# A change to a kernel

A Trainium2 kernel in raw Bass for eight cores. Each change is traced through the code before it is run; then its result is given, and at the end why.

## The inputs

From the reference program:

~~~python
D_MODEL = 1024
BATCH = 16
SEQ = 256
DEPTH = 1
DEC_BATCH = 2
DEC_SEQ = 1024
PAST_LEN = 256
GRID_W = 64
HEAD_DIM = 64
H_A = 8
H_B = 8
KV_B = 2
G_B = H_B // KV_B
W_A = H_A * HEAD_DIM
W_B = H_B * HEAD_DIM
KV_W_B = KV_B * HEAD_DIM
MIX_WIDTH = W_A + W_B
IN_WIDTH = 3 * W_A + W_B + 2 * KV_W_B
NA_ROWS = 8
NA_COLS = 16
SWA_WINDOW = 128
BLOCK = 128
D_FF = 2816
ROPE_THETA = 10000.0
EPS = 1e-6
NEG_INF = -1e30
def setup_inputs(seed: int = 0) -> dict:
    key = jax.random.key(seed)
    ks = jax.random.split(key, 24)
    nrm = lambda k, shape, s: jax.random.normal(k, shape, jnp.float32) * s
    gain = lambda k, shape: 1.0 + 0.01 * jax.random.normal(k, shape, jnp.float32)
    return {
        'x_prompt': nrm(ks[0], (BATCH, SEQ, D_MODEL), 1.0),
        'x_sample': nrm(ks[1], (DEC_BATCH, DEC_SEQ, D_MODEL), 1.0),
        'cache_a_k': nrm(ks[2], (DEC_BATCH, DEPTH, PAST_LEN, H_A, HEAD_DIM), 1.0),
        'cache_a_v': nrm(ks[3], (DEC_BATCH, DEPTH, PAST_LEN, H_A, HEAD_DIM), 1.0),
        'cache_b_k': nrm(ks[4], (DEC_BATCH, DEPTH, PAST_LEN, KV_B, HEAD_DIM), 1.0),
        'cache_b_v': nrm(ks[5], (DEC_BATCH, DEPTH, PAST_LEN, KV_B, HEAD_DIM), 1.0),
        'c': nrm(ks[6], (DEC_BATCH, D_MODEL), 1.0),
        'c_ctx': nrm(ks[7], (D_MODEL,), 1.0),
        'w_mod': nrm(ks[8], (DEPTH, D_MODEL, 6 * D_MODEL), 0.5 * D_MODEL ** -0.5),
        'b_mod': nrm(ks[9], (DEPTH, 6 * D_MODEL), 0.01),
        'g_mix_pre': gain(ks[10], (DEPTH, D_MODEL)),
        'g_mix_post': gain(ks[11], (DEPTH, D_MODEL)),
        'g_ffn_pre': gain(ks[12], (DEPTH, D_MODEL)),
        'g_ffn_post': gain(ks[13], (DEPTH, D_MODEL)),
        'w_in': nrm(ks[14], (DEPTH, D_MODEL, IN_WIDTH), D_MODEL ** -0.5),
        'rpb_a': nrm(ks[15], (DEPTH, H_A, 2 * NA_ROWS - 1, 2 * NA_COLS - 1), 0.1),
        'sink_b': nrm(ks[16], (DEPTH, KV_B, G_B), 0.5),
        'g_grp_a': gain(ks[17], (DEPTH, W_A)),
        'g_grp_b': gain(ks[18], (DEPTH, W_B)),
        'w_out': nrm(ks[19], (DEPTH, MIX_WIDTH, D_MODEL), MIX_WIDTH ** -0.5),
        'w_up': nrm(ks[20], (DEPTH, D_MODEL, 2 * D_FF), D_MODEL ** -0.5),
        'conv_w': nrm(ks[21], (DEPTH, 3, 2 * D_FF), 3 ** -0.5),
        'conv_b': nrm(ks[22], (DEPTH, 2 * D_FF), 0.01),
        'w_down': nrm(ks[23], (DEPTH, D_FF, D_MODEL), D_FF ** -0.5),
    }
~~~

## The kernel

This version passes the check below. Parts that the changes do not touch are left out, as marked.

~~~python
import numpy as np
import concourse.bass as bass
import concourse.mybir as mybir
from concourse.bass_utils import run_bass_kernel_spmd
F32 = mybir.dt.float32
BF16 = mybir.dt.bfloat16
AF = mybir.ActivationFunctionType
ALU = mybir.AluOpType
EPS = 1e-6
NEG = -30000.0
D = 1024
NW = 768
NO = 258
NKB = 514
DFF = 2816
NPAIR = 22
NWU = 14
NH2 = 772
HBW = 1161
SWW = 774
IN_SPECS = [
    ("xp", [512, D]), ("xw", [NW, D]), ("xh", [2, D]),
    ("ckt", [128, 5, 256]), ("cv", [128, 2, 640]),
    ("cst", [128, 304]), ("w_mod", [12, 128, 4096]), ("gateb", [2, 2, 2048]),
    ("w_a", [3, D, 512]), ("w_qb", [D, 512]), ("w_kv", [D, 256]),
    ("w_out", [128, 8 * D]), ("w_up", [NPAIR, 128, 2048]), ("w_down", [11, 128, 2048]),
    ("nabias", [4, 128, 2 * HBW]), ("swmask", [128, SWW]), ("ropeq", [128, 2 * NO]), ("ropek", [128, 2 * NKB]),
    ("ident", [128, 128]),
]
OUT_SPECS = [
# ... lines 31 to 34 left out
class Sem:
    def __init__(self, nc, name, plan):
        self.h = nc.alloc_semaphore(name)
        self.name = name
        self.plan = plan
        self.n = 0
    def tick(self, key, n=1):
        self.n += n
        self.plan[(self.name, key)] = self.n
        return n
    def at(self, key):
        return self.plan[(self.name, key)] if self.plan["full"] else self.plan.get((self.name, key), 1)
class Eng:
    def __init__(self, e):
        self.e = e
        self.seen = {}
    def wait_ge(self, sem, key):
        v = sem.at(key)
        if self.seen.get(sem.name, 0) < v:
            self.e.wait_ge(sem.h, v)
            self.seen[sem.name] = v
class Arena:
    def __init__(self, nc, lo, hi):
        self.nc, self.pos, self.hi = nc, lo, hi
    def take(self, name, shape, dtype, align=32):
        size = int(np.prod(shape[1:])) * mybir.dt.size(dtype)
        t = self.nc.alloc_sbuf_tensor_at(name, list(shape), dtype, offset=self.pos)
        self.pos += (size + align - 1) // align * align
        assert self.pos <= self.hi, (name, self.pos, self.hi)
        return t
def h2col(t):
    return 128 * t + t // 2 + (1 if t >= 4 else 0)
PAIRS_O = [4, 5, 6, 7, 0, 1, 2, 3]
UNITS_O = [(i, part) for i in PAIRS_O for part in (("c0", "c1", "b1", "b2") if i >= 4 else ("c0", "c1", "u1", "u2", "u3"))]
NUP = 16
def oa_segs(part):
    return {
        "c0": (258, [("C", 0, 0, 258, 0)]),
        "c1": (258, [("C", 1, 0, 258, 0)]),
        "u1": (452, [("W", 0, 0, 129, 0), ("W", 1, 0, 257, 129), ("W", 5, 193, 258, 386), ("W", 5, 0, 1, 451)]),
        "u2": (451, [("W", 2, 0, 258, 0), ("W", 4, 65, 258, 258)]),
        "u3": (258, [("W", 3, 0, 258, 0)]),
        "b1": (388, [("B", 0, 0, 129, 0), ("B", 1, 0, 257, 129), ("X", 0, 0, 258, 386)]),
        "b2": (386, [("B", 2, 1, 258, 0), ("B", 3, 129, 258, 257)]),
    }[part]
def unit_of(u):
    return (u // 8, u % 8, None) if u < NUP else (2,) + UNITS_O[u - NUP]
def first_of_pair(u):
    return u < NUP or unit_of(u)[2] == "c0"
def last_of_pair(u):
    return u < NUP or unit_of(u)[2] in ("b2", "u3")
def pair_no(u):
    return u if u < NUP else NUP + PAIRS_O.index(unit_of(u)[1])
def group_no(n):
    return n // 4
def attn(lo, hi):
    out, late = [], []
    for u in range(lo, hi + 2):
        st = []
        if u < hi:
            st.append(("qk", u))
        if u - 2 >= lo:
            st.append(("pv", u - 2))
            if last_of_pair(u - 2):
                n = pair_no(u - 2)
                st.append(("fin", n))
                if n % 4 == 3:
                    late.append((len(out) + 1, ("gn", n // 4)))
        st += [x for k, x in late if k == len(out)]
        out.append(st)
    out.append([x for k, x in late if k == len(out)])
    return out
def schedule():
    s = [("ns", 0), ("ns", 1), ("tp", 0), ("ns", 2), ("tp", 1), ("ns", 3), ("tp", 2), ("tp", 3)]
    s += [("cm", 2), ("cm", 3), ("cm", 0), ("cm", 1), ("mod", 0)]
    s += [("K", t) for t in range(4)] + [("kv", t) for t in range(4)]
    for c in range(4):
        s += [("qa", c), ("KT", c)]
    for k in range(8):
        s += [("ns", 4 + k)] if k < 6 else []
        s += [("V", k) if k < 4 else ("qb", k - 4)]
        s += [("tp", 3 + k)] if 1 <= k < 7 else []
    s += [("mod", 1)]
    wp = [("qaO", c) for c in range(4)] + [("kaW", c, g) for c in range(4) for g in range(2)]
    wp += [("gt", 4), ("gt", 5)]
    wp += [("qbO", c) for c in range(4)] + [("kbW", 0), ("kbW", 1), ("vbW",), ("vx",)] + [("vaW", t) for t in range(6)]
    pa = attn(0, NUP)
    done = 0
    for k, st in enumerate(pa):
        s += st
        upto = (k + 1) * len(wp) // len(pa)
        s += wp[done:upto]
        done = upto
    fill = [[("wo", 0, 0)], [("wo", 0, 1), ("cm", 6)], [("wo", 1, 0), ("ns", 10)], [("wo", 1, 1), ("cm", 7), ("t2", 0)],
            [("wo", 2, 0), ("ns", 11)], [("wo", 2, 1), ("t2", 1), ("cm", 8)], [("cm", 9), ("wo", 3, 0), ("ns", 12)],
            [("wo", 3, 1), ("t2", 2), ("mod2",)]]
    n = 0
    for st in attn(NUP, NUP + len(UNITS_O)):
        for x in st:
            s.append(x)
            if x[0] == "fin":
                s += fill[n]
                n += 1
    s += [("ns", 13), ("gt", 10), ("gt", 11), ("t2", 3), ("m2P",)]
    s += [("wo", 6, 0), ("wo", 6, 1), ("wo", 4, 0), ("wo", 4, 1), ("ns", 14), ("wo", 5, 0), ("wo", 5, 1), ("ns", 15)]
    s += [("up", 0), ("t2", 6), ("up", 1), ("ns", 16), ("t2", 4), ("up", 2), ("t2", 5), ("m2O",)]
    return s
SCHED = schedule()
UP_PP = [3, 0, 1, 2]
def bank_table():
    banks, before, owner = {}, {}, {}
    tn = pn = sn = an = 0
    for st in SCHED:
        k = st[0]
        if k in ("ns", "mod", "mod2", "m2P", "m2O", "fin"):
            continue
        if k == "cm" and st[1] < 4:
            b = (st[1] % 2,)
        elif k in ("tp", "KT"):
            b = (2 + tn % 2,)
            tn += 1
        elif k in ("K", "kv", "qa", "V", "qb"):
            b = (4 + pn % 4,)
            pn += 1
        elif k in ("qk", "gn"):
# ... lines 160 to 182 left out
        before[st] = prev
    return banks, before, owner
BANKS, BEFORE, LAST_OWNER = bank_table()
def evict_table():
    ev, n = {}, 0
    for st in SCHED:
# ... lines 189 to 192 left out
        elif k in ("qaO", "kaW", "vbW", "vx", "vaW"):
# ... lines 194 to 198 left out
EV = evict_table()
ROPES = [st for st in SCHED if st[0] in ("qbO", "kbW")]
Y_OF_NORM = {10: 0, 11: 1, 12: 2, 13: 3, 14: 6, 15: 4, 16: 5}
NORM_OF_Y = {y: i for i, y in Y_OF_NORM.items()}
def emit(nc, plan):
    di = {n: nc.dram_tensor(n, list(sh), F32, kind="ExternalInput") for n, sh in IN_SPECS}
    do = {n: nc.dram_tensor(n, list(sh), F32, kind="ExternalOutput") for n, sh in OUT_SPECS}
    pp = [nc.alloc_psum_tensor("pp%d" % i, [128, 1024], F32) for i in range(4)]
    ps = [pp[i // 2].ap()[:, 512 * (i % 2):512 * (i % 2) + 512] for i in range(8)]
    psb = [pp[i // 2].ap().bitcast(BF16)[:, 1024 * (i % 2):1024 * (i % 2) + 1024] for i in range(8)]
    pe, act, dve, pool, sp = Eng(nc.tensor), Eng(nc.scalar), Eng(nc.vector), Eng(nc.gpsimd), Eng(nc.sync)
    def sem(name):
        return Sem(nc, name, plan)
    pe_tp, pe_cm, pe_pj, pe_qk, pe_pv, pe_gn, pe_wo, pe_up, pe_down = (
        sem("pe_" + x) for x in ("tp", "cm", "pj", "qk", "pv", "gn", "wo", "up", "down"))
    act_norm, act_ev, act_attn, act_y, act_ffn = (sem("act_" + x) for x in ("norm", "ev", "attn", "y", "ffn"))
    dve_norm, dve_ev, dve_attn, dve_y, dve_ffn = (sem("dve_" + x) for x in ("norm", "ev", "attn", "y", "ffn"))
    pool_cast, pool_rope, pool_sq, pool_a = (sem("pool_" + x) for x in ("cast", "rope", "sq", "a"))
    l_id, l_cst, l_rope, l_ckv, l_swm, l_wo, l_wd, l_xh = (sem("l_" + x) for x in ("id", "cst", "rope", "ckv", "swm", "wo", "wd", "xh"))
    l_xp = [sem("l_xp%d" % i) for i in range(4)]
    l_xw = [sem("l_xw%d" % i) for i in range(6)]
    l_wm = [sem("l_wm%d" % i) for i in range(4)]
    l_w = {k: sem("l_w" + k) for k in ("ka", "qa", "va", "kv", "qb")}
# ... lines 222 to 228 left out
    cst = keep.take("cst_s", [128, 304], F32)
# ... lines 230 to 235 left out
    AB = keep.take("AB", [128, 2, 2, 16], F32)
# ... lines 237 to 244 left out
    w_s = {}
    for k in ("qa", "ka"):
        w_s[k] = r1.take("w" + k, [128, 8, 512], BF16)
    w_s["kv"] = r1.take("wkv", [128, 8, 256], BF16)
    for k in ("qb", "va"):
        w_s[k] = r1.take("w" + k, [128, 8, 512], BF16)
    hT_P = r1.take("hT_P", [128, 8, 512], BF16)
    hT_W = r1.take("hT_W", [128, 8, NW], BF16)
# ... lines 253 to 259 left out
    QT_O = q.take("QT_O", [128, 8, NO], BF16)
    KT_W = q.take("KT_W", [128, 4, NW], BF16)
    KB_W = q.take("KB_W", [128, NKB], BF16, 64)
    V_W = q.take("V_W", [128, 6, 512], BF16)
    V_B = q.take("V_B", [128, 512], BF16)
    V_X = q.take("V_X", [128, 128], BF16)
    KT_C = q.take("KT_C", [128, 5, 256], BF16)
    V_C = q.take("V_C", [128, 2, 640], BF16)
# ... lines 268 to 270 left out
    PT = [a.take("PT%d" % i, [128, 2, 512], BF16) for i in range(4)]
    k_lo = a.pos
    OT = [a.take("OT%d" % i, [128, 4, NO], F32) for i in range(2)]
# ... lines 274 to 281 left out
    wm = [a.take("wm%d" % i, [128, 8, 512], BF16) for i in range(2)]
# ... lines 283 to 303 left out
    QT_P = p_.take("QT_P", [128, 8, 512], BF16)
    KT_P = p_.take("KT_P", [128, 5, 512], BF16)
    V_P = p_.take("V_P", [128, 4, 640], BF16)
# ... lines 307 to 311 left out
    HB = [hb_.take("HB%d" % i, [128, 2, HBW], BF16) for i in range(2)]
# ... lines 313 to 317 left out
    SWM = sw_.take("SWM", [128, SWW], BF16)
# ... lines 319 to 333 left out
    def norm_rows(i):
        if i < 4:
            return xP[:, i, :], 128
        if i < 10:
            t = i - 4
            return (xO[:, t - 2, :] if t in (2, 3) else xws[t if t < 2 else t - 2][:]), 128
        return y_rows(Y_OF_NORM[i])[0:2]
    def y_rows(y):
        if y < 4:
            return xP[:, y, :], 128, 0
        if y < 6:
            return xO[:, y - 4, :], 128, 1
        return xH[0:2, :], 2, 1
    wup_v = di["w_up"].ap()
    MOD_SLOT = {2: 0, 3: 1, 0: 2, 1: 3}
    def mod_slot(jc):
        return MOD_SLOT[jc] if jc < 4 else jc % 2
    def tensor_program():
        def bank_free(st):
            for p in BEFORE.get(st, []):
# ... lines 354 to 356 left out
                elif k in ("qbO", "kbW"):
                    pe.wait_ge(dve_ev, p)
                elif k == "qk":
                    pe.wait_ge(act_attn, ("exp", p[1]))
# ... lines 361 to 371 left out
        def transposes(st, i):
            p = norm_rows(i)[1]
            pe.wait_ge(l_id, "all")
            pe.wait_ge(dve_norm, ("xn", i))
            for kc in range(8):
                ins = pe.e.transpose(out=psb[BANKS[st][0]][:, kc * 128:kc * 128 + p], in_=xn[i % 2][0:p, kc * 128:(kc + 1) * 128], identity=identb[0:p, 0:p])
            ins.then_inc(pe_tp.h, pe_tp.tick(st))
        def contract(pb, lhsT, rhs, first=None):
            for kc in range(8):
                if first is not None:
                    pe.wait_ge(first[kc], (first[8], kc))
                ins = pe.e.matmul(pb, lhsT=lhsT(kc), rhs=rhs(kc), start=(kc == 0), stop=(kc == 7))
            return ins
        def project(st):
            k = st[0]
            pb = ps[BANKS[st][0]]
            if k in ("K", "kv", "V", "qa", "qb"):
                piece = {"K": "ka", "kv": "kv", "V": "va", "qa": "qa", "qb": "qb"}[k]
                w = w_s[piece]
                pe.wait_ge(l_w[piece], "all")
                ts = slice(st[1] * 128, (st[1] + 1) * 128)
                if k in ("qa", "qb"):
                    ins = contract(pb[:, 0:512], lambda kc: w[:, kc, ts], lambda kc: hT_P[:, kc, :])
                else:
                    n = 256 if k == "kv" else 512
                    first = [dve_norm] * 8 + ["hP"] if st == ("K", 0) else None
                    ins = contract(pb[:, 0:n], lambda kc: hT_P[:, kc, ts], lambda kc: w[:, kc, 0:n], first)
            elif k == "KT":
                pe.wait_ge(pool_cast, ("kv", st[1]))
                for c in range(5):
                    ins = pe.e.transpose(out=psb[BANKS[st][0]][:, c * 128:(c + 1) * 128], in_=kbf[st[1]][:, c * 128:(c + 1) * 128], identity=identb[:])
            elif k in ("qaO", "qbO"):
                w = w_s[k[0:2]]
                cs = slice(st[1] * 128, (st[1] + 1) * 128)
                first = [act_norm if kc % 2 else dve_norm for kc in range(8)] + ["hW"] if st == ("qaO", 0) else None
                ins = contract(pb[:, 0:NO], lambda kc: w[:, kc, cs], lambda kc: hT_W[:, kc, 255:513], first)
            elif k == "kaW":
                cs, g0 = slice(st[1] * 128, (st[1] + 1) * 128), 384 * st[2]
                ins = contract(pb[:, 0:384], lambda kc: w_s["ka"][:, kc, cs], lambda kc: hT_W[:, kc, g0:g0 + 384])
            elif k == "kbW":
                g0 = 127 + 257 * st[1]
                ins = contract(pb[:, 0:257], lambda kc: w_s["kv"][:, kc, 0:128], lambda kc: hT_W[:, kc, g0:g0 + 257])
# ... lines 414 to 423 left out
        def condition(st):
            jc = st[1]
            pe.wait_ge(act_norm, "sT")
            pe.wait_ge(l_wm[mod_slot(jc)], jc)
            for ct in range(4):
                o = (jc % 2) * 8 + ct * 2
                for kc in range(8):
                    ins = pe.e.matmul(ps[BANKS[st][0]][:, o:o + 2], lhsT=wm[mod_slot(jc)][:, kc, ct * 128:(ct + 1) * 128], rhs=sT[:, kc, :],
                                      start=(kc == 0), stop=(kc == 7))
            ins.then_inc(pe_cm.h, pe_cm.tick(st))
        def gate(st):
            jc = st[1]
            pe.wait_ge(l_wm[mod_slot(jc)], jc)
            for kc in range(8):
                ins = pe.e.matmul(ps[BANKS[st][0]][0:2, :], lhsT=sT[:, kc, :], rhs=wm[mod_slot(jc)][:, kc, :], start=(kc == 0), stop=(kc == 7))
            ins.then_inc(pe_cm.h, pe_cm.tick(st))
# ... lines 440 to 534 left out
        def up_part(u, lo, hi):
            g, gv = u // 2, u % 2
            pu = pp[UP_PP[u % 4]]
            for kc in range(8):
                ins = pe.e.matmul(pu[:, lo:hi], lhsT=wu[g % NWU][:, kc, gv, :], rhs=h2T[:, kc, lo:hi], start=(kc == 0), stop=(kc == 7))
            return ins
        for st in SCHED:
# ... lines 542 to 605 left out
    def y_banks(y):
        if y < 7:
            return [ps[BANKS[("wo", y, hf)][0]] for hf in range(2)]
        b = 2 * UP_PP[(y - 7) % 4]
        return [ps[b], ps[b + 1]]
    def evict(eng, st, scaled, plain):
        k = st[0]
        pb = ps[BANKS[st][0]]
        pbt = psb[BANKS[st][0]]
        if k in ("tp", "t2"):
            eng.wait_ge(pe_tp, st)
        else:
            eng.wait_ge(pe_pj, st)
        if k in ("K", "kv", "V"):
            w = 256 if k == "kv" else 512
            return plain({"K": stg_k, "kv": stg_kv, "V": stg_v}[k][:, st[1], :], pb[:, 0:w])
        if k == "qa":
            return scaled(QT_P[:, st[1], :], pb[:, :])
        if k == "qb":
            return scaled(QT_P[:, 4 + st[1], :], pb[:, :])
        if k == "KT":
            return plain(KT_P[:, :, st[1] * 128:(st[1] + 1) * 128], pbt[:, 0:640].rearrange("p (c n) -> p c n", c=5))
        if k == "tp":
            i = st[1]
            dst, c0 = (hT_P, 128 * i) if i < 4 else (hT_W, 128 * (i - 4))
            return plain(dst[:, :, c0:c0 + 128], pbt[:, :].rearrange("p (c n) -> p c n", c=8))
        if k == "t2":
            src = pbt[:, :].rearrange("p (c n) -> p c n", c=8)
            if st[1] == 6:
                return plain(h2T[:, :, 514:NH2:257], src[:, :, 0:2])
            c0 = h2col(st[1])
            return plain(h2T[:, :, c0:c0 + 128], src)
        if k == "qaO":
            return scaled(QT_O[:, st[1], :], pb[:, 0:NO])
        if k == "kaW":
            return plain(KT_W[:, st[1], 384 * st[2]:384 * st[2] + 384], pb[:, 0:384])
        if k == "vaW":
            return plain(V_W[:, st[1], :], pb[:, :])
        if k == "vbW":
            return plain(V_B[:], pb[:, :])
        return plain(V_X[0:2, :], pb[0:2, 0:128])
    def scalar_program():
        def scaled(o, i):
            return act.e.activation(out=o, in_=i, func=AF.Copy, scale=0.125)
        def plain(o, i):
            return act.e.activation(out=o, in_=i, func=AF.Copy)
        def norm_stats(i):
            rows_, p = norm_rows(i)
            sm = smN[0:p, i % 4, :]
            if i < 4:
                act.wait_ge(l_xp[i], "in")
            elif i < 10:
                act.wait_ge(l_xw[i - 4], "in")
            else:
                act.wait_ge(dve_y, ("x", Y_OF_NORM[i], 1))
            if i >= 4:
                act.wait_ge(dve_norm, ("xn", i - 4))
            if i < 10:
                act.e.activation(out=junk[0:p, :], in_=rows_, func=AF.Square, accum_out=sm[:, 0:1]).then_inc(act_norm.h, act_norm.tick(("ssq", i)))
                act.wait_ge(dve_norm, "eps")
                act.wait_ge(act_norm, ("ssq", i))
            else:
                act.wait_ge(dve_norm, ("ssq", i))
            act.e.activation(out=sm[:, 1:2], in_=sm[:, 0:1], func=AF.Ln, scale=1.0 / D, bias=epsb[0:p, 0:1]).then_inc(act_norm.h, act_norm.tick(("ln", i)))
            act.wait_ge(act_norm, ("ln", i))
            act.e.activation(out=sm[:, 1:2], in_=sm[:, 1:2], func=AF.Exp, scale=-0.5).then_inc(act_norm.h, act_norm.tick(("rstd", i)))
        def post_stats(y, hf, pe_sem, junk_):
            _, p, _ = y_rows(y) if y < 7 else (None, 128, None)
# ... lines 674 to 682 left out
            act.wait_ge(act_y, ("ysq", y, 1))
            act.e.activation(out=sm[:, 3:4], in_=sm[:, 1:2], func=AF.Ln, scale=1.0 / D, bias=sm[:, 2:3]).then_inc(act_y.h, act_y.tick(("yln", y)))
            act.wait_ge(act_y, ("yln", y))
            act.e.activation(out=sm[:, 3:4], in_=sm[:, 3:4], func=AF.Exp, scale=-0.5).then_inc(act_y.h, act_y.tick(("yrs", y)))
        act.wait_ge(l_cst, "all")
        act.e.activation(out=sT[:], in_=condT, func=AF.Silu).then_inc(act_norm.h, act_norm.tick("sT"))
        act.e.activation(out=esT[:], in_=sinkT, func=AF.Exp).then_inc(act_norm.h, act_norm.tick("es"))
        for st in SCHED:
            k = st[0]
            if st == ("K", 0):
                act.wait_ge(l_w["ka"], "all")
                for t in range(6):
                    act.e.dma_start(out=xO[:, t - 2, :] if t in (2, 3) else xws[t if t < 2 else t - 2][:],
                                    in_=di["xw"].ap()[t * 128:(t + 1) * 128, :]).then_inc(l_xw[t].h, l_xw[t].tick("in", 16))
            if k == "ns":
                norm_stats(st[1])
            elif EV.get(st) == "act":
                evict(act, st, scaled, plain).then_inc(act_ev.h, act_ev.tick(st))
            elif k == "mod" and st[1] == 1:
                act.wait_ge(dve_norm, "AB0")
                for t in range(4, 10):
                    act.wait_ge(act_ev if EV[("tp", t)] == "act" else dve_ev, ("tp", t))
                for kc in range(1, 8, 2):
                    act.e.activation(out=hT_W[:, kc, :], in_=hT_W[:, kc, :], func=AF.Identity, bias=AB[:, 0, 1, 2 * kc + 1:2 * kc + 2],
                                     scale=AB[:, 0, 0, 2 * kc + 1:2 * kc + 2]).then_inc(act_norm.h, act_norm.tick(("hW", kc)))
            elif k == "qk":
                u = st[1]
                width = 512 if u < NUP else oa_segs(unit_of(u)[2])[0]
# ... lines 711 to 713 left out
                src = pp[BANKS[st][0] // 2].ap().rearrange("p (h n) -> p h n", h=2)[:, :, 0:width]
                act.e.activation(out=PT[u % 4][:, :, 0:width], in_=src, func=AF.Exp).then_inc(act_attn.h, act_attn.tick(("exp", u)))
            elif k == "fin":
                n = st[1]
# ... lines 718 to 721 left out
                else:
                    act.wait_ge(pe_pv, max(u for u in range(NUP, NUP + len(UNITS_O)) if pair_no(u) == n))
                    sums = ps[5][:, 0:NO]
                w = 256 if n < NUP else NO
                R = Rb[n % 2][:, 0:w]
# ... lines 727 to 748 left out
        for g in range(NPAIR):
            for gv in range(2):
# ... lines 751 to 754 left out
                act.e.activation(out=ta[g % 2][gv][:], in_=pp[UP_PP[u % 4]][:, 0:NH2], func=AF.Identity, bias=cbT[:, ch:ch + 1],
                                 scale=cwT[:, ch, 1:2]).then_inc(act_ffn.h, act_ffn.tick(("mid", u)))
            act.wait_ge(dve_ffn, ("taps", 2 * g))
            act.e.activation(out=ta[g % 2][0][:], in_=ta[g % 2][0][:], func=AF.Silu).then_inc(act_ffn.h, act_ffn.tick(("silu", g)))
        for d in range(6):
            for hf in range(2):
                post_stats(7 + d, hf, pe_down, fyjunk)
    PRIOR = {4: 0, 5: 1, 6: 2, 7: 3, 8: 4, 9: 5, 10: 6, 11: 7, 12: 8}
    def vector_program():
        def scaled(o, i):
            return dve.e.tensor_scalar_mul(out=o, in0=i, scalar1=0.125)
        def plain(o, i):
            return dve.e.tensor_copy(out=o, in_=i)
        def norm_scale(i):
            rows_, p = norm_rows(i)
            if i >= 10:
                dve.wait_ge(pool_rope, "end")
                dve.wait_ge(dve_y, ("x", Y_OF_NORM[i], 1))
                dve.wait_ge(act_norm, ("rstd", i - 4))
                dve.e.scalar_tensor_tensor(out=junk[0:p, :], in0=rows_, scalar=1.0, in1=rows_, op0=ALU.mult, op1=ALU.mult,
                                           accum_out=smN[0:p, i % 4, 0:1]).then_inc(dve_norm.h, dve_norm.tick(("ssq", i)))
            dve.wait_ge(act_norm, ("rstd", i))
            if i >= 2:
                dve.wait_ge(pe_tp, ("tp", i - 2) if i - 2 < 10 else ("t2", Y_OF_NORM[i - 2]))
            dve.e.tensor_scalar_mul(out=xn[i % 2][0:p, :], in0=rows_, scalar1=smN[0:p, i % 4, 1:2]).then_inc(dve_norm.h, dve_norm.tick(("xn", i)))
        def modulate(dst, w, kc, rr):
            return dve.e.tensor_scalar(out=dst, in0=dst, scalar1=AB[:, w, 0, 2 * kc + rr:2 * kc + rr + 1],
                                       scalar2=AB[:, w, 1, 2 * kc + rr:2 * kc + rr + 1], op0=ALU.mult, op1=ALU.add)
        def scales(w):
            dve.wait_ge(dve_norm, ("cm", 6 * w + 3))
            dve.e.scalar_tensor_tensor(out=AB[:, w, 0, :], in0=AB[:, w, 0, :], scalar=1.0, in1=gcol[:, w, :],
                                       op0=ALU.add, op1=ALU.mult).then_inc(dve_norm.h, dve_norm.tick("AB%d" % w))
        def post_norm(y, hf, yt):
            rows_, p, rr = y_rows(y) if y < 7 else (y_rows(y - 7)[0], 128, 0 if y < 11 else 1)
# ... lines 789 to 813 left out
        for st in SCHED:
# ... lines 815 to 817 left out
            elif EV.get(st) == "dve":
                if k == "vx":
                    dve.wait_ge(dve_norm, "eps")
                evict(dve, st, scaled, plain).then_inc(dve_ev.h, dve_ev.tick(st))
            elif k == "cm":
                jc = st[1]
                w, ab = jc // 6, 0 if jc % 6 >= 2 else 1
                o = (jc % 2) * 8
                dve.wait_ge(l_cst, "all")
                dve.wait_ge(pe_cm, st)
                dve.e.tensor_tensor(out=AB[:, w, ab, o:o + 8], in0=ps[BANKS[st][0]][:, o:o + 8], in1=bcol[:, w, ab, o:o + 8],
# ... lines 829 to 831 left out
            elif k == "mod":
                if st[1] == 0:
                    dve.wait_ge(dve_norm, ("cm", 1))
                    dve.wait_ge(dve_norm, "AB0")
                    for t in range(4):
                        dve.wait_ge(act_ev if EV[("tp", t)] == "act" else dve_ev, ("tp", t))
                    for kc in range(8):
                        modulate(hT_P[:, kc, :], 0, kc, 0).then_inc(dve_norm.h, dve_norm.tick(("hP", kc)))
                else:
                    for t in range(4, 10):
                        dve.wait_ge(act_ev if EV[("tp", t)] == "act" else dve_ev, ("tp", t))
                    for kc in range(0, 8, 2):
                        modulate(hT_W[:, kc, :], 0, kc, 1).then_inc(dve_norm.h, dve_norm.tick(("hW", kc)))
            elif k == "gt":
                jc = st[1]
                w, hf = jc // 6, jc % 2
                dve.wait_ge(l_bg[w], "all")
                dve.wait_ge(pe_cm, st)
                dve.e.tensor_tensor(out=bg[w][:, hf, 0, :], in0=ps[BANKS[st][0]][0:2, :], in1=bg[w][:, hf, 0, :],
                                    op=ALU.add).then_inc(dve_norm.h, dve_norm.tick(st))
                dve.wait_ge(dve_norm, st)
                dve.e.tensor_tensor(out=bg[w][:, hf, 0, :], in0=bg[w][:, hf, 0, :], in1=bg[w][:, hf, 1, :],
                                    op=ALU.mult).then_inc(dve_norm.h, dve_norm.tick(("gate", jc)))
            elif k in ("qbO", "kbW"):
                r = ROPES.index(st)
                w = NO if k == "qbO" else 257
                t0, t1 = rtmp[2 * (r % 2)][:, 0:w], rtmp[2 * (r % 2) + 1][:, 0:w]
                pb = ps[BANKS[st][0]][:, 0:w]
                dve.wait_ge(l_rope, "all")
                if r == 0:
                    dve.wait_ge(s_kv, "all")
                    dve.wait_ge(pool_cast, ("kv", 3))
                if r >= 2:
                    dve.wait_ge(pool_rope, r - 2)
# ... lines 866 to 930 left out
    def gpsimd_program():
        def load_mod(jc):
            slot = mod_slot(jc)
            pool.e.dma_start(out=wm[slot][:].rearrange("p k n -> p (k n)"), in_=di["w_mod"].ap()[jc]).then_inc(l_wm[slot].h, l_wm[slot].tick(jc, 16))
        def load_w(k, src):
            pool.e.dma_start(out=w_s[k][:], in_=src.rearrange("(k p) n -> p k n", p=128)).then_inc(l_w[k].h, l_w[k].tick("all", 16))
        def load_hb(i):
            pool.e.dma_start(out=HB[i % 2][:].rearrange("p h n -> p (h n)"), in_=di["nabias"].ap()[i]).then_inc(l_hb[i % 2].h, l_hb[i % 2].tick(i, 16))
        def load_up(g):
            pool.e.dma_start(out=wu[g % NWU][:].rearrange("p k v n -> p (k v n)"), in_=wup_v[g]).then_inc(l_wu[g % NWU].h, l_wu[g % NWU].tick(g, 16))
        def load_down(k):
            pool.e.dma_start(out=wd[:, 2 * k:2 * k + 2, :].rearrange("p g n -> p (g n)"), in_=di["w_down"].ap()[k]).then_inc(l_wd.h, l_wd.tick("all", 16))
        pool.e.dma_start(out=identb[:], in_=di["ident"].ap()).then_inc(l_id.h, l_id.tick("all", 16))
        for jc in (2, 3, 0, 1):
            load_mod(jc)
        load_w("ka", di["w_a"].ap()[0])
        load_w("kv", di["w_kv"].ap())
        load_w("qa", di["w_a"].ap()[1])
        load_w("va", di["w_a"].ap()[2])
        load_w("qb", di["w_qb"].ap())
        pool.e.dma_start(out=KT_C[:].rearrange("p c n -> p (c n)"), in_=di["ckt"].ap().rearrange("p c n -> p (c n)")).then_inc(l_ckv.h, l_ckv.tick("k", 16))
        pool.e.dma_start(out=V_C[:].rearrange("p c n -> p (c n)"), in_=di["cv"].ap().rearrange("p c n -> p (c n)")).then_inc(l_ckv.h, l_ckv.tick("all", 16))
        pool.wait_ge(pe_cm, ("cm", 2))
        load_mod(4)
        pool.wait_ge(pe_cm, ("cm", 3))
        load_mod(5)
        nwu = 0
        for st in SCHED:
            k = st[0]
            if k in ("K", "kv", "V"):
                t = st[1]
                src = {"K": stg_k, "kv": stg_kv, "V": stg_v}[k][:, t, :]
                pool.wait_ge(act_ev if EV[st] == "act" else dve_ev, st)
                if k == "K":
                    ins = pool.e.tensor_copy(out=kbf[t][:, 0:512], in_=src)
                elif k == "V":
                    ins = pool.e.tensor_copy(out=V_P[:, t, 0:512], in_=src)
                else:
                    pool.e.tensor_copy(out=V_P[:, t, 512:640], in_=src[:, 128:256])
                    ins = pool.e.tensor_copy(out=kbf[t][:, 512:640], in_=src[:, 0:128])
                ins.then_inc(pool_cast.h, pool_cast.tick(st))
            elif st == ("kaW", 3, 1):
                pool.wait_ge(pe_pj, st)
                pool.e.dma_start(out=wo[:].rearrange("p c n -> p (c n)"), in_=di["w_out"].ap()).then_inc(l_wo.h, l_wo.tick("all", 16))
                pool.wait_ge(pe_pj, ("KT", 3))
                pool.e.dma_start(out=SWM[:], in_=di["swmask"].ap()).then_inc(l_swm.h, l_swm.tick("all", 16))
            elif k == "gt" and st[1] < 6 or k == "cm" and st[1] >= 6:
                pool.wait_ge(pe_cm, st)
                load_mod(st[1] + 2)
            elif k in ("qbO", "kbW"):
# ... lines 981 to 984 left out
                dst = QT_O[:, 4 + st[1], :] if k == "qbO" else KB_W[:, 257 * st[1]:257 * st[1] + 257]
                pool.wait_ge(l_rope, "all")
                pool.wait_ge(dve_ev, st)
                pool.e.tensor_tensor(out=t1, in0=t1, in1=table, op=ALU.mult).then_inc(pool_rope.h, pool_rope.tick(("sin", r)))
                pool.wait_ge(pool_rope, ("sin", r))
# ... lines 990 to 1027 left out
    LAST_PROJ = [st for st in SCHED if st[0] in ("qaO", "kaW", "qbO", "kbW", "vbW", "vx", "vaW")][-1]
    def sync_program():
        def load_x(dst, src, sem_):
            sp.e.dma_start(out=dst, in_=src).then_inc(sem_.h, sem_.tick("in", 16))
        sp.e.dma_start(out=cst[:], in_=di["cst"].ap()).then_inc(l_cst.h, l_cst.tick("all", 16))
        for t in range(4):
            load_x(xP[:, t, :], di["xp"].ap()[t * 128:(t + 1) * 128, :], l_xp[t])
        sp.e.dma_start(out=bg[0][:].rearrange("r h b n -> r (h b n)"), in_=di["gateb"].ap()[0]).then_inc(l_bg[0].h, l_bg[0].tick("all", 16))
        load_x(xH[:], di["xh"].ap(), l_xh)
        for st in SCHED:
            k = st[0]
            if k in ("K", "kv", "V"):
                ts = slice(st[1] * 128, (st[1] + 1) * 128)
                sp.wait_ge(act_ev if EV[st] == "act" else dve_ev, st)
                if k == "kv":
                    sp.e.dma_start(out=do["nbk"].ap()[ts, :], in_=stg_kv[:, st[1], 0:128]).then_inc(s_kv.h, s_kv.tick((st, "k"), 16))
                    sp.e.dma_start(out=do["nbv"].ap()[ts, :], in_=stg_kv[:, st[1], 128:256]).then_inc(s_kv.h, s_kv.tick("all", 16))
                elif k == "K":
                    sp.e.dma_start(out=do["nak"].ap()[ts, :], in_=stg_k[:, st[1], :]).then_inc(s_k.h, s_k.tick("all", 16))
                else:
                    sp.e.dma_start(out=do["nav"].ap()[ts, :], in_=stg_v[:, st[1], :]).then_inc(s_v.h, s_v.tick("all", 16))
            elif st == ("mod", 1):
                sp.wait_ge(pe_tp, ("tp", 9))
                sp.wait_ge(act_norm, ("ssq", 9))
                sp.e.dma_start(out=rope_q[:].rearrange("p t n -> p (t n)"), in_=di["ropeq"].ap()).then_inc(l_rope.h, l_rope.tick("q", 16))
                sp.e.dma_start(out=rope_k[:].rearrange("p t n -> p (t n)"), in_=di["ropek"].ap()).then_inc(l_rope.h, l_rope.tick("all", 16))
            elif k == "gt":
                w, hf = st[1] // 6, st[1] % 2
                if w == 1:
                    for y in (6, 4, 5):
                        sp.wait_ge(dve_y, ("yst", y))
                sp.wait_ge(dve_norm, ("gate", st[1]))
                for rr in range(2):
                    src = bass.AP(bg[w], rr * 2048 + hf * 1024, [[2048, 1], [0, 128], [1, 512]])
                    sp.e.dma_start(out=Gbc[:, rr, hf * 512:(hf + 1) * 512], in_=src).then_inc(l_gate[w].h, l_gate[w].tick("all", 16))
            elif st == ("qk", NUP + len(UNITS_O) - 1):
                sp.wait_ge(pe_qk, st[1])
                sp.e.dma_start(out=bg[1][:].rearrange("r h b n -> r (h b n)"), in_=di["gateb"].ap()[1]).then_inc(l_bg[1].h, l_bg[1].tick("all", 16))
        for d in range(6):
            x_ap = y_rows(d)[0]
            dst = do["y_p"].ap()[d * 128:(d + 1) * 128, :] if d < 4 else do["y_s"].ap()[(d - 4) * 128:(d - 3) * 128, :]
            for hf in range(2):
                sl = slice(hf * 512, (hf + 1) * 512)
                sp.wait_ge(dve_y, ("x", 7 + d, hf))
                sp.e.dma_start(out=dst[:, sl], in_=x_ap[:, sl]).then_inc(s_y.h, s_y.tick(d, 16))
        sp.wait_ge(s_y, 5)
# ... lines 1074 to 1078 left out
def build_program():
    plan = {"full": False}
    emit(bass.Bass("TRN2", target_bir_lowering=False), plan)
    plan["full"] = True
    nc = bass.Bass("TRN2", target_bir_lowering=False)
    emit(nc, plan)
    return nc
def _window(j):
    if j in (1, 2):
        rows = [4 * j - 4 + k for k in range(12)]
    elif j == 0:
        rows = [4, 5, 6, 7, 0, 1, 2, 3, 4, 5, 6, 7]
    else:
        rows = [8, 9, 10, 11, 12, 13, 14, 15, 8, 9, 10, 11]
    win = np.concatenate([64 * r + np.arange(64) for r in rows])
    if j >= 2:
        win[752:768] = 64 * (4 * j - 5) + np.arange(48, 64)
    return win
# ... lines 1097 to 1100 left out
    done = np.zeros((NO, 1024), bool)
# ... lines 1102 to 1133 left out
def _rope(pos):
    inv = (1.0 / (10000.0 ** (np.arange(16, dtype=np.float32) / 16))).astype(np.float32)
    cos = np.zeros((64, len(pos)), np.float32)
    sin = np.zeros((64, len(pos)), np.float32)
    for d in range(64):
        ang = ((pos // 64 if d < 32 else pos % 64).astype(np.float32) * inv[d % 16]).astype(np.float32)
        cos[d] = np.cos(ang)
        sin[d] = np.sin(ang) * (-1.0 if d % 32 < 16 else 1.0)
    return np.stack([np.concatenate([cos, cos], 0), np.concatenate([sin, sin], 0)], 1)
_CACHE = {}
def kernel(x_prompt, x_sample, cache_a_k, cache_a_v, cache_b_k, cache_b_v, c, c_ctx,
# ... lines 1145 to 1164 left out
    gpost = [f(g_mix_post[0]), f(g_ffn_post[0])]
    gateb = np.stack([np.stack([bm[2 + 3 * w].reshape(2, 512), gpost[w].reshape(2, 512)], 1).reshape(2048) for w in range(2)])
    shared = {
        "w_mod": f(f(w_mod[0]).reshape(8, 128, 12, 512).transpose(2, 1, 0, 3).reshape(12, 128, 4096)),
        "gateb": f(np.stack([gateb, gateb], 1)),
        "w_a": f(np.stack([w_in[:, 512:1024], w_in[:, 0:512], w_in[:, 1024:1536]])),
        "w_qb": f(w_in[:, 1536:2048][:, order]),
# ... lines 1172 to 1179 left out
    for core in range(8):
# ... lines 1181 to 1191 left out
        bias = np.full((8, 128, HBW), NEG, np.float32)
# ... lines 1193 to 1210 left out
    R = res.results
# ... lines 1212 to 1220 left out
~~~

## The check

Each version is built for the chip and then run in the instruction-level simulator with its race detector on. The run must end, and the outputs must be finite and agree with the reference within bounds. A version can fail by a data race, a semaphore race, a deadlock, NaN or inf, wrong values, a read of memory that it has not written, or a refusal by the build. The simulator fills memory that was never written with NaN and refuses most reads of bytes that still belong to an earlier tile.

## Change 1, to the kernel above

~~~diff
--- before.py
+++ after.py
@@ -21,7 +21,7 @@
 IN_SPECS = [
     ("xp", [512, D]), ("xw", [NW, D]), ("xh", [2, D]),
     ("ckt", [128, 5, 256]), ("cv", [128, 2, 640]),
-    ("cst", [128, 304]), ("w_mod", [12, 128, 4096]), ("gateb", [2, 2, 2048]),
+    ("cst", [128, 304]), ("w_mod", [D, 6 * D]), ("gateb", [2, 2, 2048]),
     ("w_a", [3, D, 512]), ("w_qb", [D, 512]), ("w_kv", [D, 256]),
     ("w_out", [128, 8 * D]), ("w_up", [NPAIR, 128, 2048]), ("w_down", [11, 128, 2048]),
     ("nabias", [4, 128, 2 * HBW]), ("swmask", [128, SWW]), ("ropeq", [128, 2 * NO]), ("ropek", [128, 2 * NKB]),
@@ -106,25 +106,25 @@
     return out
 def schedule():
     s = [("ns", 0), ("ns", 1), ("tp", 0), ("ns", 2), ("tp", 1), ("ns", 3), ("tp", 2), ("tp", 3)]
-    s += [("cm", 2), ("cm", 3), ("cm", 0), ("cm", 1), ("mod", 0)]
-    s += [("K", t) for t in range(4)] + [("kv", t) for t in range(4)]
+    s += [("cm", 2), ("cm", 3), ("cm", 0), ("cm", 1), ("mod", 0, 0)]
+    s += [("kv", t) for t in range(4)] + [("K", t) for t in range(4)]
     for c in range(4):
         s += [("qa", c), ("KT", c)]
-    for k in range(8):
-        s += [("ns", 4 + k)] if k < 6 else []
-        s += [("V", k) if k < 4 else ("qb", k - 4)]
-        s += [("tp", 3 + k)] if 1 <= k < 7 else []
-    s += [("mod", 1)]
-    wp = [("qaO", c) for c in range(4)] + [("kaW", c, g) for c in range(4) for g in range(2)]
-    wp += [("gt", 4), ("gt", 5)]
-    wp += [("qbO", c) for c in range(4)] + [("kbW", 0), ("kbW", 1), ("vbW",), ("vx",)] + [("vaW", t) for t in range(6)]
+    s += [("V", t) for t in range(4)] + [("qb", 0), ("qb", 1), ("qb", 2), ("ns", 4), ("qb", 3), ("ns", 5), ("tp", 4)]
+    wp = [("kaW", c, 0) for c in range(4)] + [("kaW", c, 1) for c in range(4)] + [("qaO", c) for c in range(4)]
+    wp += [("gt", 4), ("gt", 5)] + [("vaW", t) for t in range(6)]
+    wp += [("qbO", c) for c in range(4)] + [("kbW", 0), ("kbW", 1), ("vbW",), ("vx",)]
+    rows_in = [[("ns", 6), ("tp", 5)], [("ns", 7), ("tp", 6), ("mod", 1, 0)], [("ns", 8), ("tp", 7)], [("ns", 9), ("tp", 8)], [("tp", 9), ("mod", 1, 1)]]
     pa = attn(0, NUP)
     done = 0
     for k, st in enumerate(pa):
         s += st
-        upto = (k + 1) * len(wp) // len(pa)
-        s += wp[done:upto]
-        done = upto
+        if k < len(rows_in):
+            s += rows_in[k]
+        if k >= 3:
+            upto = (k - 2) * len(wp) // (len(pa) - 3)
+            s += wp[done:upto]
+            done = upto
     fill = [[("wo", 0, 0)], [("wo", 0, 1), ("cm", 6)], [("wo", 1, 0), ("ns", 10)], [("wo", 1, 1), ("cm", 7), ("t2", 0)],
             [("wo", 2, 0), ("ns", 11)], [("wo", 2, 1), ("t2", 1), ("cm", 8)], [("cm", 9), ("wo", 3, 0), ("ns", 12)],
             [("wo", 3, 1), ("t2", 2), ("mod2",)]]
@@ -150,7 +150,7 @@
             continue
         if k == "cm" and st[1] < 4:
             b = (st[1] % 2,)
-        elif k in ("tp", "KT"):
+        elif k == "KT" or k == "tp" and st[1] < 4:
             b = (2 + tn % 2,)
             tn += 1
         elif k in ("K", "kv", "qa", "V", "qb"):
@@ -345,6 +345,7 @@
             return xO[:, y - 4, :], 128, 1
         return xH[0:2, :], 2, 1
     wup_v = di["w_up"].ap()
+    wmod_v = di["w_mod"].ap().rearrange("(k p) n -> p k n", p=128)
     MOD_SLOT = {2: 0, 3: 1, 0: 2, 1: 3}
     def mod_slot(jc):
         return MOD_SLOT[jc] if jc < 4 else jc % 2
@@ -394,20 +395,21 @@
                     ins = contract(pb[:, 0:512], lambda kc: w[:, kc, ts], lambda kc: hT_P[:, kc, :])
                 else:
                     n = 256 if k == "kv" else 512
-                    first = [dve_norm] * 8 + ["hP"] if st == ("K", 0) else None
+                    first = [dve_norm] * 8 + ["hP"] if st == ("kv", 0) else None
                     ins = contract(pb[:, 0:n], lambda kc: hT_P[:, kc, ts], lambda kc: w[:, kc, 0:n], first)
             elif k == "KT":
                 pe.wait_ge(pool_cast, ("kv", st[1]))
+                pe.wait_ge(pool_cast, ("K", st[1]))
                 for c in range(5):
                     ins = pe.e.transpose(out=psb[BANKS[st][0]][:, c * 128:(c + 1) * 128], in_=kbf[st[1]][:, c * 128:(c + 1) * 128], identity=identb[:])
             elif k in ("qaO", "qbO"):
                 w = w_s[k[0:2]]
                 cs = slice(st[1] * 128, (st[1] + 1) * 128)
-                first = [act_norm if kc % 2 else dve_norm for kc in range(8)] + ["hW"] if st == ("qaO", 0) else None
-                ins = contract(pb[:, 0:NO], lambda kc: w[:, kc, cs], lambda kc: hT_W[:, kc, 255:513], first)
+                ins = contract(pb[:, 0:NO], lambda kc: w[:, kc, cs], lambda kc: hT_W[:, kc, 255:513])
             elif k == "kaW":
                 cs, g0 = slice(st[1] * 128, (st[1] + 1) * 128), 384 * st[2]
-                ins = contract(pb[:, 0:384], lambda kc: w_s["ka"][:, kc, cs], lambda kc: hT_W[:, kc, g0:g0 + 384])
+                first = [dve_norm] * 8 + ["hW%d" % st[2]] if st[1] == 0 else None
+                ins = contract(pb[:, 0:384], lambda kc: w_s["ka"][:, kc, cs], lambda kc: hT_W[:, kc, g0:g0 + 384], first)
             elif k == "kbW":
                 g0 = 127 + 257 * st[1]
                 ins = contract(pb[:, 0:257], lambda kc: w_s["kv"][:, kc, 0:128], lambda kc: hT_W[:, kc, g0:g0 + 257])
@@ -660,7 +662,7 @@
                 act.wait_ge(dve_y, ("x", Y_OF_NORM[i], 1))
             if i >= 4:
                 act.wait_ge(dve_norm, ("xn", i - 4))
-            if i < 10:
+            if i < 4:
                 act.e.activation(out=junk[0:p, :], in_=rows_, func=AF.Square, accum_out=sm[:, 0:1]).then_inc(act_norm.h, act_norm.tick(("ssq", i)))
                 act.wait_ge(dve_norm, "eps")
                 act.wait_ge(act_norm, ("ssq", i))
@@ -689,8 +691,8 @@
         act.e.activation(out=esT[:], in_=sinkT, func=AF.Exp).then_inc(act_norm.h, act_norm.tick("es"))
         for st in SCHED:
             k = st[0]
-            if st == ("K", 0):
-                act.wait_ge(l_w["ka"], "all")
+            if st == ("V", 0):
+                act.wait_ge(l_w["va"], "all")
                 for t in range(6):
                     act.e.dma_start(out=xO[:, t - 2, :] if t in (2, 3) else xws[t if t < 2 else t - 2][:],
                                     in_=di["xw"].ap()[t * 128:(t + 1) * 128, :]).then_inc(l_xw[t].h, l_xw[t].tick("in", 16))
@@ -698,13 +700,6 @@
                 norm_stats(st[1])
             elif EV.get(st) == "act":
                 evict(act, st, scaled, plain).then_inc(act_ev.h, act_ev.tick(st))
-            elif k == "mod" and st[1] == 1:
-                act.wait_ge(dve_norm, "AB0")
-                for t in range(4, 10):
-                    act.wait_ge(act_ev if EV[("tp", t)] == "act" else dve_ev, ("tp", t))
-                for kc in range(1, 8, 2):
-                    act.e.activation(out=hT_W[:, kc, :], in_=hT_W[:, kc, :], func=AF.Identity, bias=AB[:, 0, 1, 2 * kc + 1:2 * kc + 2],
-                                     scale=AB[:, 0, 0, 2 * kc + 1:2 * kc + 2]).then_inc(act_norm.h, act_norm.tick(("hW", kc)))
             elif k == "qk":
                 u = st[1]
                 width = 512 if u < NUP else oa_segs(unit_of(u)[2])[0]
@@ -770,7 +765,11 @@
             if i >= 10:
                 dve.wait_ge(pool_rope, "end")
                 dve.wait_ge(dve_y, ("x", Y_OF_NORM[i], 1))
-                dve.wait_ge(act_norm, ("rstd", i - 4))
+            if not (i < 4):
+                if i < 10:
+                    dve.wait_ge(l_xw[i - 4], "in")
+                if i >= 4:
+                    dve.wait_ge(act_norm, ("rstd", i - 4))
                 dve.e.scalar_tensor_tensor(out=junk[0:p, :], in0=rows_, scalar=1.0, in1=rows_, op0=ALU.mult, op1=ALU.mult,
                                            accum_out=smN[0:p, i % 4, 0:1]).then_inc(dve_norm.h, dve_norm.tick(("ssq", i)))
             dve.wait_ge(act_norm, ("rstd", i))
@@ -838,10 +837,11 @@
                     for kc in range(8):
                         modulate(hT_P[:, kc, :], 0, kc, 0).then_inc(dve_norm.h, dve_norm.tick(("hP", kc)))
                 else:
-                    for t in range(4, 10):
+                    g = st[2]
+                    for t in range(4 + 3 * g, 7 + 3 * g):
                         dve.wait_ge(act_ev if EV[("tp", t)] == "act" else dve_ev, ("tp", t))
-                    for kc in range(0, 8, 2):
-                        modulate(hT_W[:, kc, :], 0, kc, 1).then_inc(dve_norm.h, dve_norm.tick(("hW", kc)))
+                    for kc in range(8):
+                        modulate(hT_W[:, kc, 384 * g:384 * g + 384], 0, kc, 1).then_inc(dve_norm.h, dve_norm.tick(("hW%d" % g, kc)))
             elif k == "gt":
                 jc = st[1]
                 w, hf = jc // 6, jc % 2
@@ -931,7 +931,7 @@
     def gpsimd_program():
         def load_mod(jc):
             slot = mod_slot(jc)
-            pool.e.dma_start(out=wm[slot][:].rearrange("p k n -> p (k n)"), in_=di["w_mod"].ap()[jc]).then_inc(l_wm[slot].h, l_wm[slot].tick(jc, 16))
+            pool.e.dma_start(out=wm[slot][:], in_=wmod_v[:, :, jc * 512:(jc + 1) * 512]).then_inc(l_wm[slot].h, l_wm[slot].tick(jc, 16))
         def load_w(k, src):
             pool.e.dma_start(out=w_s[k][:], in_=src.rearrange("(k p) n -> p k n", p=128)).then_inc(l_w[k].h, l_w[k].tick("all", 16))
         def load_hb(i):
@@ -943,8 +943,8 @@
         pool.e.dma_start(out=identb[:], in_=di["ident"].ap()).then_inc(l_id.h, l_id.tick("all", 16))
         for jc in (2, 3, 0, 1):
             load_mod(jc)
+        load_w("kv", di["w_kv"].ap())
         load_w("ka", di["w_a"].ap()[0])
-        load_w("kv", di["w_kv"].ap())
         load_w("qa", di["w_a"].ap()[1])
         load_w("va", di["w_a"].ap()[2])
         load_w("qb", di["w_qb"].ap())
@@ -969,7 +969,7 @@
                     pool.e.tensor_copy(out=V_P[:, t, 512:640], in_=src[:, 128:256])
                     ins = pool.e.tensor_copy(out=kbf[t][:, 512:640], in_=src[:, 0:128])
                 ins.then_inc(pool_cast.h, pool_cast.tick(st))
-            elif st == ("kaW", 3, 1):
+            elif st == ("qaO", 3):
                 pool.wait_ge(pe_pj, st)
                 pool.e.dma_start(out=wo[:].rearrange("p c n -> p (c n)"), in_=di["w_out"].ap()).then_inc(l_wo.h, l_wo.tick("all", 16))
                 pool.wait_ge(pe_pj, ("KT", 3))
@@ -1046,9 +1046,9 @@
                     sp.e.dma_start(out=do["nak"].ap()[ts, :], in_=stg_k[:, st[1], :]).then_inc(s_k.h, s_k.tick("all", 16))
                 else:
                     sp.e.dma_start(out=do["nav"].ap()[ts, :], in_=stg_v[:, st[1], :]).then_inc(s_v.h, s_v.tick("all", 16))
-            elif st == ("mod", 1):
+            elif st == ("mod", 1, 1):
                 sp.wait_ge(pe_tp, ("tp", 9))
-                sp.wait_ge(act_norm, ("ssq", 9))
+                sp.wait_ge(dve_norm, ("ssq", 9))
                 sp.e.dma_start(out=rope_q[:].rearrange("p t n -> p (t n)"), in_=di["ropeq"].ap()).then_inc(l_rope.h, l_rope.tick("q", 16))
                 sp.e.dma_start(out=rope_k[:].rearrange("p t n -> p (t n)"), in_=di["ropek"].ap()).then_inc(l_rope.h, l_rope.tick("all", 16))
             elif k == "gt":
@@ -1165,7 +1165,7 @@
     gpost = [f(g_mix_post[0]), f(g_ffn_post[0])]
     gateb = np.stack([np.stack([bm[2 + 3 * w].reshape(2, 512), gpost[w].reshape(2, 512)], 1).reshape(2048) for w in range(2)])
     shared = {
-        "w_mod": f(f(w_mod[0]).reshape(8, 128, 12, 512).transpose(2, 1, 0, 3).reshape(12, 128, 4096)),
+        "w_mod": f(w_mod[0]),
         "gateb": f(np.stack([gateb, gateb], 1)),
         "w_a": f(np.stack([w_in[:, 512:1024], w_in[:, 0:512], w_in[:, 1024:1536]])),
         "w_qb": f(w_in[:, 1536:2048][:, order]),
~~~

### Trace

1. Hunks in order.
- `IN_SPECS`: `w_mod` becomes `[D, 6*D]`.
- `schedule()`: kv goes before K. `tp` 4..9 and `ns` 6..9 move into prompt attention. `("mod",1)` splits into `("mod",1,0)` and `("mod",1,1)`. `wp` is reordered and starts at k=3.
- `bank_table`: only `tp` 0..3 keep banks 2/3.
- `wmod_v`: a new DRAM view.
- `project`: first-waits move to `("kv",0)` and to `kaW` with c=0; KT gains a wait on the K cast.
- ACT: Square only for i<4; xw loads move to `("V",0)` behind `l_w["va"]`; its odd-kc modulation is removed.
- DVE: sum of squares for i>=4; modulation by halves of 384 columns.
- GPSIMD: strided `w_mod` load, kv weights before ka, `wo` load after `("qaO",3)`.
- SP: rope loads keyed on `("mod",1,1)` and `dve_norm` ssq 9.
- Host: `w_mod` passed flat.

2. Does the weight view give the same numbers? The old host array held at [jc][p][k][n] the value w_mod[128k+p, 512jc+n]. `rearrange("(k p) n -> p k n", p=128)` sliced at `jc*512` names the same element. The tile is used as `wm[...][:, kc, ...]` with 8 kc and 512 columns, so shapes match. The load casts float32 to BF16, and it stays on `pool`; the Trainium skill's DMA page ties casts to the GPSIMD path. The partition is dim 0 of the SBUF side. The last slice ends at 12*512 = 6144 = 6*D. Closed.

3. Does the schedule place every item? `wp` has 4+4+4+2+6+4+4 = 28 entries. `attn(0,16)` yields 18 stages plus one, 19; the divisor is 16. At k=3 upto=1 (`kaW 0,0`), at k=4 upto=3, at k=5 upto=5 (`kaW 3,0` and `kaW 0,1`), at k=18 upto=28. All are emitted. `("mod",1,0)` is at k=1 and `("mod",1,1)` at k=4, each before its first reader.

4. Does each projection see modulated rows? mod(1,0) waits on tp 4..6, whose columns are 0:384; mod(1,1) waits on tp 7..9, columns 384:768. `kaW(0,0)` waits each `("hW0",kc)`, `kaW(0,1)` each `("hW1",kc)`. `kaW(c,0)` reads only 0:384. `qaO` reads 255:513 without a first list, but its position follows all eight `kaW` items and the tensor queue has already passed `("hW1",7)`. vaW, qbO, kbW, vbW and vx follow too. Those waits are on one semaphore incremented in DVE order. The removed ACT block carried the `AB0` wait; DVE already passed `dve.wait_ge(dve_norm, "AB0")` in mod 0. No `("hW",kc)` reader is left in the printed lines.

5. Could the prompt hT_P or kbf be read early? The first contraction is now `("kv",0)`, which holds the hP waits. K and the rest follow on the same engine. kbf columns 0:512 come from the K cast, 512:640 from the kv cast. With kv now first, the old wait on `("kv",c)` would no longer imply K; the added `pe.wait_ge(pool_cast, ("K", st[1]))` closes that.

6. Norm for i=4..9: ACT waits `l_xw`, `xn i-4`, then `dve_norm ("ssq", i)`. DVE waits `l_xw`, then `rstd i-4`, issues the sum with `.tick(("ssq", i))`, then waits `rstd i`. No cycle: the DVE increment precedes its wait. For smN slot i%4, column 0 was last read by Ln i-4, ordered by rstd i-4; ACT's write of column 1 follows xn i-4, its last reader.

7. `junk` now changes owner at i=4. Can ACT's Square 3 collide with DVE's write? DVE waited `rstd 3` in `norm_scale(3)`, and rstd 3 follows ssq 3 on ACT through a wait. Ordered. Between DVE ssq i and ssq i+1 lies the wait on rstd i, which itself needed ssq i complete. Inputs are fp32 SBUF with an accumulator, the form already used for i>=10.

8. xn reuse: ns 6 needs tp 4, which is emitted before k=0; ns 7 at k=1 needs tp 5 at k=0; ns 9 at k=3 needs tp 7 at k=2; ns 10 needs tp 8. All these waits point backward in SCHED. In k=0 ACT does exp 0 before ns 6; exp needs only qk 0, which PE issues before tp 5. No ring of waits appears.

9. Do the rope loads reach bytes still in use? `sp.wait_ge(pe_tp, ("tp", 9))` covers xn 9 and so the last read of the xws rows, and `dve_norm ssq 9` covers the last early junk write, now made by DVE. Old Squares lie before these. Consumers wait `l_rope "all"`.

10. Is `wo` safe over the qa and ka weights? K, qa and kaW precede `qaO(3)` on the tensor queue, and matmuls complete in order by the TensorE page of the Trainium skill. `("qaO",3)` is the last reader of both tensors, so waiting on its `pe_pj` value suffices. gt 4/5 still follow it in GPSIMD's order, so loads of mod 6/7 wait on gates 4/5 as before. `LAST_PROJ` is computed and becomes `("vx",)`, which increments `pe_pj` since evict waits for it.

11. xw loads: `l_w["va"]` is incremented by a DMA issued before any GPSIMD wait, so ACT cannot stall for ever. ns 4 comes after `("V",0)` in SCHED, so the loads are issued before their waits.

12. Banks: `tp` 4..9 fall through to a branch in the left-out part of `bank_table`, and the release waits sit in the left-out part of `bank_free`. One BF16 transpose set is 1024*2 = 2048 bytes, a single bank, and `psb` indexes any of the eight. BEFORE is rebuilt from the new SCHED. Nothing printed shows a conflict.

13. Overlap of regions is the remaining place. Attention (PT, OT) and the first KT_W evictions now overlap in time with xws and xn. `kaW(0,0)` may be evicted before tp 9. Arena bases are left out, so whether q or a shares bytes with xws cannot be formed; KT_C and V_C in q are filled at the start without a wait, which speaks for q being separate at least there. SWM still waits KT 3; rtmp still waits `s_kv` and the `kv 3` cast, and kv order inside itself is unchanged.

14. Weighing: every printed dependency of the reordering closes. The riskiest new access is DVE's write of `junk` and smN during attention, closed by `dve.wait_ge(act_norm, ("rstd", i - 4))` and DVE's earlier waits on rstd 3 and on rstd i-1. The residual risk is an unseen overlay or bank release, most likely a data race. The forecast is that the version passes.

Verdict before the run: it passes the check (chance of passing: 71 in 100).

### Result

The version passed the check. It also gave the right result on a Trainium2 chip.

## Why change 1 passed

A near version failed with a data race:

~~~text
RaceCondition: Single-core race (core 0)
READ(kbf0_127) without proper synchronization with prior op WRITE(kbf0_127) which is Pool instruction #27, but this READ is only synchronized with Pool instructions through #20.
Prior Instruction I-4367 :  PL TensorCopy out=[dt.bfloat16@kbf0_127_set:[[640, 128], [1, 512]]] in=[dt.float32@stg_k_112_set:[[2048, 128], [1, 512]]]  update:S[pool_cast]++1
Current Instruction I-409 :  PE Matmult out=[dt.bfloat16@pp1_set:[[2048, 128], [1, 128]]] in=[dt.bfloat16@identb_44_set:[[128, 128], [1, 128]], dt.bfloat16@kbf0_127_set:[[640, 128], [1, 128]]] start_tensor_calc=True stop_tensor_calc=True is_transpose=True tile_size=(128, 128) tile_position=(0, 0) 
~~~

From that version to this one:

~~~diff
--- before.py
+++ after.py
@@ -400,4 +400,5 @@
             elif k == "KT":
                 pe.wait_ge(pool_cast, ("kv", st[1]))
+                pe.wait_ge(pool_cast, ("K", st[1]))
                 for c in range(5):
                     ins = pe.e.transpose(out=psb[BANKS[st][0]][:, c * 128:(c + 1) * 128], in_=kbf[st[1]][:, c * 128:(c + 1) * 128], identity=identb[:])
~~~

The place most easily broken is `kbf[t]`, which two Pool copies fill: columns 0:512 under the K stage, 512:640 under the kv stage. Both tick `pool_cast`, and `KT` transposes all five 128-column blocks. With K first, waiting for `("kv", c)` implied the earlier K tick. This change puts the four kv stages first, so that wait covers none of the K casts. The added `pe.wait_ge(pool_cast, ("K", st[1]))` restores the order.

The near version lacks only that line. Its message names the pair: Pool's `TensorCopy` from `stg_k` into the first 512 elements of `kbf0`, Pool #27, against a PE transpose reading 128 of them, synchronized only through #20. The gap fits: after kv 0's second copy, kv 1 to 3 issue six copies, and K 0 is the seventh. The rule, from the code and the message, is that a semaphore threshold orders only the increments up to it.

The other reordered accesses have their waits. `("kv", 0)` carries the hP list, `kaW` with c=0 carries hW0 and hW1, and DVE's first `junk` write, at i=4, comes after its own wait for `("rstd", 3)`, which follows ACT's Square of i=3.

The trace in hindsight. The forecast was right. Step 5 decided it: kv first no longer implies K, and the added wait closes that.

Step 1 is false in "`tp` 4..9 and `ns` 6..9 move into prompt attention": `rows_in` holds tp 5 to 9, and `("tp", 4)` stands before the loop, as step 8 says. Step 10 is false in "`("qaO",3)` is the last reader of both tensors": it reads only `w_s["qa"]`. The last reader of `w_s["ka"]` is `("kaW", 3, 1)`, which stands before it on the tensor queue, so the wait still covers both.

Step 12 rested on left-out bank lines, step 10's overlay of `wo` and step 13's arena bases likewise; step 13's separateness of q was a guess. The pass settles these doubts for the simulator run; the reported chip result is a right output, not a proof of every ordering.

To carry over. When stages that tick one semaphore are reordered, check each consumer that relied on a later tick to imply an earlier one, and confirm it now waits for every producer of the bytes it reads.
